# Sequence trunk: S5 state-space layer, GLU, feed-forward blocks and RG-LRU

A Trainium2 kernel in Tile, and a series of changes to it. Each change is traced through the code, then its result is given.

Weights are loaded by DMA, split into a high and a low F32R part by `convert_hi` and `convert_lo`, and multiplied in `mm3` as three products accumulated in PSUM. PSUM is four tags, `mm0` to `mm3`, each with one slot of two banks, and `psum(i)` picks the tag. The S5 part runs inside `with tc.manual_schedule():`, read here as keeping each engine's instructions in code order. A prologue builds parameters, projections and the first operators, and a loop over eight steps `s` then runs states, lags, scans and outputs in a software pipeline. TensorE fills PSUM, ScalarE and VectorE empty it, GpSimd builds the carries, and DRAM tiles re-order rows; the framework's dependencies and the slot counts of the tags order all of them.

## The inputs

The reference program's inputs, by name, type and shape:

~~~text
x_prompt: float32 [1, 512, 1024]
x_sample: float32 [8, 8, 1024]
state_s5_re: float32 [1, 8, 64, 64]
state_s5_im: float32 [1, 8, 64, 64]
state_rg_h: float32 [1, 8, 1024]
state_rg_conv: float32 [1, 8, 3, 1024]
state_ffn_conv: float32 [2, 8, 2, 5632]
meta_tokens: float32 [16, 1024]
s5_w_in: float32 [1, 1024, 1024]
s5_lam_re: float32 [1, 64, 64]
s5_lam_im: float32 [1, 64, 64]
s5_log_step: float32 [1, 64]
s5_b_re: float32 [1, 64, 64, 16]
s5_b_im: float32 [1, 64, 64, 16]
s5_c_re: float32 [1, 64, 16, 64]
s5_c_im: float32 [1, 64, 16, 64]
s5_d: float32 [1, 1024]
s5_w_out: float32 [1, 1024, 2048]
rg_w_in: float32 [1, 1024, 2048]
rg_conv_w: float32 [1, 4, 1024]
rg_conv_b: float32 [1, 1024]
rg_w_gates: float32 [1, 4, 256, 512]
rg_b_gates: float32 [1, 2048]
rg_lam: float32 [1, 1024]
rg_w_out: float32 [1, 1024, 1024]
ffn_w_up: float32 [2, 1024, 5632]
ffn_conv_w: float32 [2, 3, 5632]
ffn_conv_b: float32 [2, 5632]
ffn_w_down: float32 [2, 2816, 1024]
ln_g: float32 [2, 2, 1024]
ln_b: float32 [2, 2, 1024]
~~~

## The kernel

This version passes the check below. Parts that the changes do not touch are left out, as marked.

~~~python
import math
from contextlib import ExitStack
import concourse.bass as bass
import concourse.tile as tile
from concourse import mybir
from concourse.masks import make_identity
F32 = mybir.dt.float32
F32R = mybir.dt.float32r
I32 = mybir.dt.int32
AF = mybir.ActivationFunctionType
ALU = mybir.AluOpType
P = 128
NT = 592
TP = 528
HALF = 296
C0 = 216
DM = 8
FT = 22
NP = 32
CH = 8
NK = 74
KP = 66
ALPHA = 4.0 ** 0.25
EPS = 1e-5
MAGIC = 1.5 * 2.0 ** 23
GROUPS = ((0, 8), (8, 15), (15, 22))
AHEAD = (8, 15)
NQ = 4
NG = 2 * NQ
SHARED = (2, 5, 7)
CENTER = 4
S5_COLS = dict(lre=(0, 32), lim=(32, 64), ls=(64, 96), dsk=(96, 104), sre=(104, 360), sim=(360, 616),
               sst=(616, 1128))
S5_N0, S5_N = 104, 1128
SM_COLS = dict(fcw=(0, 264), fcb=(264, 352), rcw=(352, 384), rcb=(384, 392), bg=(392, 408), lam=(408, 416),
               lng=(416, 448), lnb=(448, 480), h0=(480, 544), rhist=(544, 736))
SM_N = 736
# ... lines 38 to 47 left out
def rg_keys():
    x = lambda n: [("rgin", DM + 2 * n), ("rgin", DM + 2 * n + 1)] if n < 4 else []
    gate = lambda n: [("rgin", 2 * n), ("rgin", 2 * n + 1)] if n < 4 else []
    keys = x(0) + x(1) + gate(0) + [("rgg", 0)]
    for n in range(1, 4):
        keys += x(n + 1) + [("rgg", n)] + gate(n)
    return keys + [("rgout", m) for m in range(DM)]
def trunk(tc, x, xn, s5p, s5bc, smp, fhist, w5i, w5o, wri, wrg, wro, wup, wdn, o_y, o_s5, o_rgh, o_rgc, o_ffc):
    nc = tc.nc
    V, G, A, T = nc.vector, nc.gpsimd, nc.scalar, nc.tensor
    with ExitStack() as ctx:
        cst = ctx.enter_context(tc.tile_pool(name="cst", bufs=1))
        wp = ctx.enter_context(tc.tile_pool(name="wp", bufs=1))
        hlp = ctx.enter_context(tc.tile_pool(name="hlp", bufs=1))
        rp = ctx.enter_context(tc.tile_pool(name="rp", bufs=1))
        RES = [rp.tile([P, NT], F32, name=f"res{m}") for m in range(DM)]
        pp = ctx.enter_context(tc.tile_pool(name="pp", bufs=1, space=bass.MemoryType.PSUM))
        order = [0, 1, 2, 3]
        def psum(i=None):
            i = order[0] if i is None else i
            order.remove(i)
            order.append(i)
            return pp.tile([P, 1024], F32, tag=f"mm{i}", name="mm")
# ... lines 71 to 92 left out
        def load(to):
            while at["load"] < min(to, len(keys)):
                src, kk = source(keys[at["load"]])
                t = wp.tile([P, 8, P], F32, tag="wraw", name="wraw", bufs=3)
                nc.sync.dma_start(t[:, 0:kk, :], src)
                raw[at["load"]] = (t, kk)
                at["load"] += 1
        def convert_hi(to):
            while at["hi"] < min(to, len(keys)):
                t, kk = raw[at["hi"]]
                hi = wp.tile([P, 8, P], F32R, tag="whi", name="whi", bufs=4)
                A.activation(hi[:, 0:kk, :], t[:, 0:kk, :], AF.Copy)
                ready[at["hi"]] = [hi, None]
                at["hi"] += 1
        def convert_lo(to, eng=V):
            while at["conv"] < min(to, len(keys)):
                t, kk = raw.pop(at["conv"])
                hi = ready[at["conv"]][0]
                lo = wp.tile([P, 8, P], F32R, tag="wlo", name="wlo", bufs=4)
                eng.tensor_tensor(lo[:, 0:kk, :], t[:, 0:kk, :], hi[:, 0:kk, :].bitcast(F32), op=ALU.subtract)
                ready[at["conv"]][1] = lo
                at["conv"] += 1
        def pump(load_to, conv_to, eng=V):
            load(load_to)
            while at["conv"] < min(conv_to, len(keys)):
                convert_hi(at["conv"] + 1)
                convert_lo(at["conv"] + 1, eng)
        def weights(key, ahead=True, eng=V):
            i = at["get"]
            assert keys[i] == key, (keys[i], key)
            at["get"] += 1
            if ahead:
                pump(i + 5, i + 3, eng)
            return ready.pop(i)
        def mm3(out, w, k, xh, xl, start, stop):
            hi, lo = w
            T.matmul(out, hi[:, k, :], xh, start=start, stop=False)
            T.matmul(out, hi[:, k, :], xl, start=False, stop=False)
            T.matmul(out, lo[:, k, :], xh, start=False, stop=stop)
        def part(ps, w, srcs, cols, k0=0, k1=None, first=True, last=True, wk=0):
            k1 = len(srcs) if k1 is None else k1
            into(ps[:, C0 + cols[0]:C0 + cols[1]], w, srcs, cols, k0, k1, first, last, wk)
        def into(out, w, srcs, cols, k0, k1, first, last, wk=0):
            c0, c1 = cols
            for k in range(k0, k1):
                xh, xl = srcs[k]
                mm3(out, w, wk + k, xh[:, c0:c1], xl[:, c0:c1], first and k == k0, last and k == k1 - 1)
        def split(src, hi, lo, scols=slice(0, NT)):
            A.activation(hi[:, scols], src[:, scols], AF.Copy)
            V.tensor_tensor(lo[:, scols], src[:, scols], hi[:, scols].bitcast(F32), op=ALU.subtract)
        ident = cst.tile([P, P], F32, name="ident")
        make_identity(nc, ident)
        ones = cst.tile([P, P], F32, name="ones")
        V.memset(ones, 1.0 / 1024.0)
        sm = cst.tile([P, SM_N], F32, name="sm")
# ... lines 148 to 155 left out
        def hlpair():
            return (hlp.tile([P, NT], F32R, tag="hl", name="hi", bufs=16),
                    hlp.tile([P, NT], F32R, tag="hl", name="lo", bufs=16))
        def expm1_steps(pool, src, shape, name, both=True):
            def t(tag, dt=F32):
                return pool.tile(shape, dt, tag=f"ex_{tag}_{shape[1]}", name=f"{name}_{tag}")
# ... lines 162 to 180 left out
            ex = pool.tile(shape, F32, name=f"{name}_ex")
# ... lines 182 to 189 left out
            res = pool.tile(shape, F32, name=f"{name}_em1")
# ... lines 191 to 193 left out
        def expm1(*args):
            g = expm1_steps(*args)
            while True:
                try:
                    next(g)
                except StopIteration as end:
                    return end.value
        FULL = ((0, HALF), (HALF, NT))
        HX = [hlpair() for _ in range(DM)]
        GY, GL, GW = [None] * DM, {}, {}
        def glu_part(m, h, k1, ahead=True):
            if m not in GW:
                GW[m] = (weights(("s5out", m), ahead), weights(("s5out", m + DM), ahead))
            ps, k0 = GL.pop((m, h), None) or (psum(), 0)
            c0, c1 = FULL[h]
            for i, w in enumerate(GW[m]):
                for k in range(k0, k1):
                    mm3(ps[:, 512 * i:512 * i + HALF], w, k, GY[k][0][:, c0:c1], GY[k][1][:, c0:c1], k == 0, k == DM - 1)
            GL[m, h] = ps, k1
        with ExitStack() as c5:
            dp = c5.enter_context(tc.tile_pool(name="dp", bufs=1, space=bass.MemoryType.DRAM))
            s5 = c5.enter_context(tc.tile_pool(name="s5", bufs=1))
            sp0 = s5.tile([P, S5_N0], F32, name="sp0")
            nc.sync.dma_start(sp0, s5p[:, 0:S5_N0])
            sp1 = s5.tile([P, 2, NP, 8], F32, name="sp1")
            bB = s5.tile([P, DM, 2, NQ * 16], F32, name="bB")
            col = lambda n: sp0[:, S5_COLS[n][0]:S5_COLS[n][1]]
            lre, lim, ls, dsk = col("lre"), col("lim"), col("ls"), col("dsk")
            sb = s5.tile([P, 2 * CH - 1, 16], F32, name="lagsb")
            G.memset(sb[:, 0:CH - 1, :], 0.0)
            diag = s5.tile([P, 16], F32, name="diag")
# ... lines 225 to 227 left out
            bsts = [s5.tile([P, 2, NQ, 32], F32, name=f"bst{b}") for b in range(2)]
            for t in bsts:
                G.memset(t, 0.0)
            sel_a, sel_b = (s5.tile([P, NQ, 16, CH], F32, name=f"sel{n}") for n in range(2))
# ... lines 232 to 239 left out
            apr, api, nai = (s5.tile([P, NP, CH + 1], F32, name=f"ap{n}") for n in range(3))
            G.memset(apr[:, :, 0:1], 1.0)
            G.memset(api[:, :, 0:1], 0.0)
            def wide():
                return s5.tile([P, 2, HALF], F32, tag="t", name="t", bufs=4)
            stage = [RES[k] if k < 4 else wide().rearrange("p a t -> p (a t)") for k in range(DM)]
            def split_x(k, h):
                c = slice(HALF * h, HALF * h + HALF)
                nc.sync.dma_start(stage[k][:, c], x[k, :, c])
                A.activation(HX[k][0][:, c], stage[k][:, c], AF.Copy)
                V.tensor_tensor(HX[k][1][:, c], stage[k][:, c], HX[k][0][:, c].bitcast(F32), op=ALU.subtract)
            S = [P, NP]
            cnt = [0]
            def small(shape=None, dt=F32):
                cnt[0] += 1
                if shape is not None:
                    return s5.tile(shape, dt, name=f"pv{cnt[0]}")
                n, slots = cnt[0], NT // NP
                v = RES[DM - 1 - n // slots][:, NP * (n % slots):NP * (n % slots) + NP]
                return v if dt == F32 else v.bitcast(dt)
# ... lines 260 to 263 left out
            def tt(a, b, op, out):
                V.tensor_tensor(out, a, b, op=op)
# ... lines 266 to 343 left out
            bb = s5.tile([P, DM, 2, NQ, 16], F32, name="bb")
            bT = bB.rearrange("p q a c -> p q (a c)")
            aT = s5.tile([P, DM // 2, P], F32, name="aT")
            apw = RES[4][:, 0:512].rearrange("p (q r i j) -> p q r i j", q=DM, r=2, i=NQ)
            def bbar(a0, a1):
                n = a1 - a0
                shape = [P, n, NQ, 16]
                t = wide()
                t1, t2 = (t[:, i, 0:64 * n].rearrange("p (q i h) -> p q i h", q=n, h=16) for i in range(2))
                qv = [v[:, NQ * a0:NQ * a1].rearrange("p (q i) -> p q i", i=NQ)[:, :, :, None].to_broadcast(shape)
                      for v in (qr, qi)]
                br, bi = (bB[:, a0:a1, a].rearrange("p q (i h) -> p q i h", h=16) for a in range(2))
                for (a, b, op), r in zip(((br, bi, ALU.subtract), (bi, br, ALU.add)), range(2)):
                    V.tensor_tensor(t1, a, qv[0], op=ALU.mult)
                    V.tensor_tensor(t2, b, qv[1], op=ALU.mult)
                    V.tensor_tensor(bb[:, a0:a1, r], t1, t2, op=op)
            sm8 = s5.tile([P, 2, NP, 8], F32, name="sm8")
            m8b = m8[:, :, None].to_broadcast([P, NP, 8])
            hold = s5.tile([P, NP, 2, 9], F32, name="hold")
            sxt = [s5.tile([P, 2, NQ, NK + 1], F32, name=f"sx{b}") for b in range(2)]
            for t in sxt:
                G.memset(t[:, :, :, 0:1], 0.0)
            PD = []
            U, XW, CC, BST, VV, BT, TOE = {}, {}, {}, {}, {}, {}, {}
            UT, UD, GD, PJ, PH, D0, ST, FL = {}, {}, {}, {}, {}, {}, {}, {}
            def by_group(dram):
                return dram.rearrange("c t -> (c t)").rearrange("(g p k) -> p g k", g=NG, k=NK)
            def project(m, h):
                if h == 0:
                    UT[m] = (weights(("s5in", m), False), s5.tile([P, NT], F32, tag="ut", name="ut", bufs=2))
                w, ut = UT[m]
                c0, c1 = FULL[h]
                ps = psum((0, 3)[(len(PD) + (m > 4)) % 2])[:, 0:HALF]
                PD.append(m)
                for k in range(DM):
                    mm3(ps, w, k, HX[k][0][:, c0:c1], HX[k][1][:, c0:c1], k == 0, k == DM - 1)
                PJ[m, h] = ps
            def projected(m, h):
                c0, c1 = FULL[h]
                A.activation(UT[m][1][:, c0:c1], PJ.pop((m, h)), AF.Copy)
                if h == 1:
                    UD[m] = dp.tile([P, NT], F32, name=f"ud{m}")
                    nc.scalar.dma_start(UD[m], UT[m][1])
            def fetch_u(q):
                U[q] = s5.tile([P, NG, NK], F32, tag="u", name="u", bufs=3)
                nc.sync.dma_start(U[q], by_group(UD.pop(q)))
            def phases(a):
                n2 = 2 * NQ
                ph = s5.tile([P, NK, n2], I32, tag="ph", name="ph")
                V.tensor_copy(ph[:, 0, :], ph8[:, n2 * a:n2 * a + n2])
                n = 1
                while n < KP:
                    w = min(n, KP - n)
                    V.tensor_tensor(ph[:, n:n + w, :], ph[:, 0:w, :], ph[:, n - 1:n, :].to_broadcast([P, w, n2]),
                                    op=ALU.add)
                    n += w
                V.tensor_copy(ph[:, KP:NK, :], ph[:, 0:1, :].to_broadcast([P, NK - KP, n2]))
                pc = s5.tile([P, NK, n2], I32, tag="t", name="pc", bufs=4)
                V.tensor_tensor(pc.rearrange("p k q -> p (k q)"), ph.rearrange("p k q -> p (k q)"),
                                quarter.to_broadcast([P, NK * n2]), op=ALU.add)
                PH[a] = ph, pc
            def tables(a):
                for t, c in zip(PH.pop(a), (HALF, 0)):
                    for i in range(2):
                        A.activation(RES[2 * a + i][:, c:c + HALF].rearrange("p (q k) -> p q k", q=NQ),
                                     t[:, :, NQ * i:NQ * i + NQ].rearrange("p k i -> p i k"), AF.Sin,
                                     scale=2 * math.pi / 2.0 ** 32)
            def fetch_c(q):
                CC[q] = s5.tile([P, 256], F32, tag="bc", name="bc", bufs=2)
                nc.sync.dma_start(CC[q], s5bc[q, :, 128:384])
            def assemble(q):
                cc = CC[q].rearrange("p (a i g h) -> p a i g h", a=2, g=2, h=16)
                c = s5.tile([P, 2, NQ, 16], F32, tag="cq", name="cq", bufs=2)
                bst = bsts[q % 2]
                for g in range(2):
                    rows = slice(64 * g, 64 * g + 64)
                    A.activation(c[rows, 0], cc[rows, g, :, g, :], AF.Copy)
                    A.activation(c[rows, 1], cc[rows, 1 - g, :, g, :], AF.Copy, scale=-1.0)
                    for r in range(2):
                        A.activation(bst[rows, r, :, 16 * g:16 * g + 16], bb[rows, q, r], AF.Copy)
                CC[q] = c
            def turn(dst, srcs):
                pt = psum(2)
                for n, s_ in enumerate(srcs):
                    T.transpose(pt[:, n * P:(n + 1) * P], s_, ident)
                n = len(srcs)
                A.activation(dst, pt[:, 0:n * P].rearrange("p (n s) -> p n s", n=n), AF.Copy)
            def turn_b(a0, a1):
                turn(bT[:, a0:a1], [bb[:, q].rearrange("p r i h -> p (r i h)") for q in range(a0, a1)])
            def flip_b(q):
                BT[q] = s5.tile([P, 3, NQ * P], F32, tag="bt", name="bt")
                pt = psum(0 if q > 2 else 1).rearrange("p (r c) -> p r c", r=2)
                for i in range(NQ):
                    for r in range(2):
                        rows = slice(64 * r, 64 * r + 64)
                        T.matmul(pt[:, r, i * P:(i + 1) * P], sel_b[rows, i].rearrange("p h j -> p (h j)"),
                                 bT[rows, q, :], start=True, stop=True)
                FL[q] = pt
            def flipped(q):
                pt = FL.pop(q)
                A.activation(BT[q][:, 0:2], pt, AF.Copy)
                A.activation(BT[q][:, 2], pt[:, 1], AF.Copy, scale=-1.0)
            def spread(q):
                XW[q] = pt = psum(2).rearrange("p (r c) -> p r c", r=2)
                for i in range(NQ):
                    for r in range(2):
                        rows = slice(32 * (q % 2 * 2 + r), 32 * (q % 2 * 2 + r) + 32)
                        T.matmul(pt[:, r, i * P:(i + 1) * P], sel_a[rows, i].rearrange("p h j -> p (h j)"),
                                 aT[rows, q // 2, :], start=True, stop=True)
            def operators(q):
                b3, pt = BT.pop(q), XW[q]
                XW[q] = s5.tile([P, 2, 2, NQ * P], F32, tag="xw", name="xw")
                for r, part in enumerate((b3[:, 0:2], b3[:, 0:3:2])):
                    V.tensor_tensor(XW[q][:, r], part, pt[:, r:r + 1, :].to_broadcast([P, 2, NQ * P]), op=ALU.mult)
            def carries(q):
                c = CC[q]
                VV[q] = v = s5.tile([P, 4, NQ, CH, 16], F32, tag="v", name="v", bufs=2)
                sh = [P, NQ, CH, 16]
                for m, (a, b) in enumerate(((0, apr), (1, api), (0, nai), (1, apr))):
                    G.tensor_tensor(v[:, m], c[:, a, :, None, :].to_broadcast(sh),
                                    b[:, NQ * q:NQ * q + NQ, 1:CH + 1, None].to_broadcast(sh), op=ALU.mult)
            def lags(q):
                v, c, bst = VV[q], CC.pop(q), bsts[q % 2]
                pl = psum(0 if q < DM - 1 else 2)
                for n in range(2):
                    for i in range(NQ):
                        T.matmul(pl[32 * i:32 * i + 32, 0:16], bst[:, n, i, :], c[:, n, i, :], start=n == 0, stop=n == 1)
                for n in range(4):
                    for i in range(NQ):
                        T.matmul(pl[32 * i:32 * i + 32, 16:P], bst[:, n // 2, i, :],
                                 v[:, n, i, 0:CH - 1, :].rearrange("p d h -> p (d h)"), start=n == 0, stop=n == 3)
                BST[q] = pl
            def windows(q):
                pl = BST.pop(q)
                A.activation(sb[:, CH:2 * CH - 1, :].rearrange("p d h -> p (d h)"), pl[:, 16:P], AF.Copy)
                V.scalar_tensor_tensor(sb[:, CH - 1, :], diag, dsk[:, q:q + 1], pl[:, 0:16],
                                       op0=ALU.mult, op1=ALU.add)
                TOE[q] = dp.tile([NG, P, P], F32, name=f"td{q}")
                src = bass.AP(tensor=sb.tensor, offset=sb.offset, ap=[sb.ap[0], [16, CH], [1, P]])
                nc.sync.dma_start(TOE[q].rearrange("g (h j) c -> (g h) j c", j=CH), src)
            def fetch_lags(q):
                lagged = s5.tile([P, NG, P], F32, tag="lagged", name="lagged", bufs=2)
                nc.sync.dma_start(lagged, TOE[q].rearrange("g p c -> p g c"))
                TOE[q] = lagged
            def decays(q):
                d0 = s5.tile([P, NQ, NK], F32, tag="d0", name="d0")
                A.activation(d0, m8[:, NQ * q:NQ * q + NQ, None].to_broadcast([P, NQ, NK]), AF.Copy)
                G.memset(d0[:, :, 0:1], 0.0)
                G.memset(d0[:, :, KP:NK], 0.0)
                D0[q] = d0
            def states(q):
                u, x_ = U[q], XW.pop(q)
                pb, pt = [], psum(1)
                for n, terms in enumerate(((x_[:, 0, 0], x_[:, 1, 1]), (x_[:, 1, 0], x_[:, 0, 1]))):
                    ps = pt[:, 512 * n:512 * n + HALF]
                    for i in range(NQ):
                        for t, w in enumerate(terms):
                            for g in range(2):
                                T.matmul(ps[64 * g:64 * g + 64, NK * i:NK * i + NK],
                                         w[:, P * i + 64 * g:P * i + 64 * g + 64], u[:, 2 * i + g, :],
                                         start=t == 0, stop=t == 1)
                    pb.append(ps)
                ST[q] = pb
            both = [P, 2, HALF]
            def scans(q):
                cs_ = RES[q].rearrange("p (a t) -> p a t", a=2)
                a, b = (v[:, None, :].to_broadcast(both) for v in ST.pop(q))
                m1, m2 = wide(), wide()
                V.tensor_tensor(m1, a, cs_, op=ALU.mult)
                V.tensor_tensor(m2, b, cs_, op=ALU.mult)
                V.tensor_tensor(m1[:, 0], m1[:, 0], m2[:, 1], op=ALU.add)
                V.tensor_tensor(m1[:, 1], m2[:, 0], m1[:, 1], op=ALU.subtract)
                v = m1.rearrange("p a (q k) -> p a q k", q=NQ)[:, :, :, KP:NK]
                V.tensor_tensor(v, v, sm8[:, :, NQ * q:NQ * q + NQ, :], op=ALU.add)
                d0 = D0.pop(q).rearrange("p q k -> p (q k)")
                for r in range(2):
                    V.tensor_tensor_scan(m1[:, r], d0, m1[:, r], 0.0, ALU.mult, ALU.add)
                ST[q] = m1, m2
            def turned(q):
                cs_ = RES[q].rearrange("p (a t) -> p a t", a=2)
                m1, m2 = ST.pop(q)
                m3 = wide()
                V.tensor_tensor(m2, m1[:, 0:1].to_broadcast(both), cs_, op=ALU.mult)
                V.tensor_tensor(m3, m1[:, 1:2].to_broadcast(both), cs_, op=ALU.mult)
                sx = sxt[q % 2]
                quad = lambda t: t.rearrange("p (q k) -> p q k", q=NQ)
                V.tensor_tensor(sx[:, 0, :, 1:NK + 1], quad(m2[:, 0]), quad(m3[:, 1]), op=ALU.subtract)
                V.tensor_tensor(sx[:, 1, :, 1:NK + 1], quad(m2[:, 1]), quad(m3[:, 0]), op=ALU.add)
            def ends(q):
                sx, n = sxt[q % 2], slice(NQ * q, NQ * q + NQ)
                A.activation(hold[:, n].rearrange("p n r s -> p r n s"), sx[:, :, :, KP:NK + 1], AF.Copy)
                A.activation(sx[:, :, :, KP:NK], sp1[:, :, n, :], AF.Copy)
            def outputs(q):
                v, toe, u, sx = VV.pop(q), TOE.pop(q), U.pop(q), sxt[q % 2]
                gu = s5.tile([P, NG, NK], F32, tag="gu", name="gu", bufs=2)
                pt = psum(3)
                ps = [pt[:, 512 * g:512 * g + HALF] for g in range(2)]
                at_ = lambda g, i: ps[g][:, NK * i:NK * i + NK]
                for i in range(NQ):
                    for m in range(4):
                        for g in range(2):
                            rows = slice(64 * g, 64 * g + 64)
                            T.matmul(at_(g, i), v[rows, m, i].rearrange("p d h -> p (d h)"), sx[rows, m // 2, i, 0:NK],
                                     start=i + m == 0, stop=False, skip_group_check=True)
                for i in range(NQ):
                    for g in range(2):
                        T.matmul(at_(g, i), toe[:, 2 * i + g, :], u[:, 2 * i + g, :], start=False, stop=True,
                                 skip_group_check=True)
                gv = gu.rearrange("p (i g) k -> p i g k", g=2)
                for g in range(2):
                    A.activation(gv[:, :, g, :], ps[g].rearrange("p (i k) -> p i k", i=NQ), AF.Gelu_apprx_tanh)
                GD[q] = dp.tile([P, NT], F32, name=f"gd{q}")
                nc.scalar.dma_start(by_group(GD[q]), gu)
            def fetch_gy(q):
                gd = by_group(GD.pop(q)).rearrange("(j h) g k -> g h j k", j=CH)
                for g in range(NG):
                    nc.sync.dma_start(RES[q][16 * g:16 * g + 16, :].rearrange("p (j k) -> p j k", j=CH), gd[g])
            def run(f, q, *a):
                if 0 <= q < DM:
                    f(q, *a)
            def residual(m0, m1):
                for m in range(m0, m1):
                    nc.sync.dma_start(RES[m], xn[m])
            def gy_views(q):
                return RES[q].rearrange("p (j k) -> p k j", j=CH), [t.rearrange("p (k j) -> p k j", j=CH) for t in GY[q]]
            def gy_hi(q):
                GY[q] = hlpair()
                gy, (hi, lo) = gy_views(q)
                A.activation(hi, gy, AF.Copy)
            def gy_lo(q):
                gy, (hi, lo) = gy_views(q)
                V.tensor_tensor(lo, gy, hi.bitcast(F32), op=ALU.subtract)
            def split_gy(q):
                gy_hi(q)
                gy_lo(q)
            ahead = parameters()
            def some(n):
                for _ in range(n):
                    next(ahead, None)
            def convert_next():
                convert_hi(at["conv"] + 1)
                convert_lo(at["conv"] + 1)
            def projection(m, h):
                project(m, h)
                projected(m, h)
            with tc.manual_schedule():
                some(24)
                for k in range(DM):
                    split_x(k, 0)
                    if k == 0:
                        load(1)
                        convert_next()
                    some(1)
                    if k == 3:
                        load(2)
                project(0, 0)
                convert_next()
                project(1, 0)
                for k in range(DM):
                    split_x(k, 1)
                    some(2)
                load(3)
                nc.sync.dma_start(bB, s5bc[:, :, 0:128].rearrange("q p (a c) -> p q a c", a=2))
                projected(0, 0)
                project(0, 1)
                projected(1, 0)
                some(20)
                convert_next()
                load(4)
                nc.sync.dma_start(sp1, s5p[:, S5_COLS["sre"][0]:S5_COLS["sim"][1]].rearrange(
                    "p (r n s) -> p r n s", r=2, s=8))
                load(5)
                fetch_c(0)
                fetch_c(1)
                project(1, 1)
                projected(0, 1)
                some(20)
                convert_next()
                some(200)
                projected(1, 1)
                projection(2, 0)
                bbar(0, 2)
                projection(2, 1)
                load(6)
                turn(aT, [apw[:, 2 * n:2 * n + 2].rearrange("p q r i j -> p (q r i j)") for n in range(DM // 2)])
                turn_b(0, 2)
                convert_next()
                project(3, 0)
                flip_b(0)
                projected(3, 0)
                flipped(0)
                spread(0)
                phases(0)
                operators(0)
                convert_next()
                load(8)
                project(3, 1)
                fetch_u(0)
                tables(0)
                assemble(0)
                carries(0)
                decays(0)
                projected(3, 1)
                G.tensor_tensor(sm8[:, 0], sp1[:, 0], m8b, op=ALU.mult)
                G.tensor_tensor(sm8[:, 1], sp1[:, 1], m8b, op=ALU.mult)
                bbar(2, 5)
                assemble(1)
                flip_b(1)
                flipped(1)
                convert_next()
                fetch_c(2)
                nc.sync.dma_start(sm, smp)
                projection(4, 0)
                turn_b(2, 5)
                projection(4, 1)
                for s in range(DM):
                    last = s == DM - 1
                    run(ends, s - 1)
                    run(fetch_u, s + 1)
                    run(fetch_c, s + 3)
                    load(min(at["conv"] + 3, 12))
                    if 1 < s < DM - 1:
                        flipped(s + 1)
                    if at["conv"] < 12:
                        convert_hi(at["conv"] + 1)
                    states(s)
                    lags(s)
                    scans(s)
                    windows(s)
                    run(assemble, s + 2)
                    run(gy_hi, s - 3)
                    run(decays, s + 1)
                    if not last:
                        spread(s + 1)
                        operators(s + 1)
                    fetch_lags(s)
                    if s == 0:
                        projection(5, 0)
                        convert_next()
                        projection(5, 1)
                    if s == 1:
                        projection(7, 0)
                    run(outputs, s - 1)
                    run(fetch_gy, s - 2)
                    turned(s)
                    run(carries, s + 1)
                    if s == 1:
                        projection(7, 1)
                    run(flip_b, s + 2)
                    if at["conv"] < 12:
                        convert_lo(at["hi"])
                    if s == 0:
                        flipped(2)
                        phases(1)
                        tables(1)
                        convert_next()
                        projection(6, 0)
                        bbar(5, 8)
                        phases(2)
                        tables(2)
                        projection(6, 1)
                        turn_b(5, 8)
                        phases(3)
                        tables(3)
                    run(gy_lo, s - 3)
                    if s == 6:
                        GL[0, 0] = psum(0), 0
                        glu_part(0, 0, 4, False)
                a, b = DM - 2, DM - 1
                while at["conv"] < 12:
                    convert_next()
                glu_part(0, 0, 5, False)
                GL[0, 1] = psum(1), 0
                glu_part(0, 1, 5, False)
                ends(b)
                split_gy(a - 1)
                fetch_gy(a)
                residual(0, 4)
                outputs(b)
                load(15)
                GL[1, 0] = psum(2), 0
                glu_part(1, 0, 6, False)
                glu_part(0, 0, 6, False)
                glu_part(0, 1, 6, False)
                fetch_gy(b)
                split_gy(a)
                GL[1, 1] = psum(3), 0
                glu_part(1, 1, 6, False)
                for m in range(2):
                    for h in range(2):
                        glu_part(m, h, b, False)
                st = s5.tile([P, NP, 2, 9], F32, tag="gu", name="st", bufs=2)
                for r in range(2):
                    for g in range(2):
                        A.activation(st[64 * r:64 * r + 64, :, g, :], hold[64 * g:64 * g + 64, :, r, :], AF.Copy)
                nc.sync.dma_start(o_s5, st.rearrange("p n g s -> p (n g) s"))
                residual(4, 7)
                split_gy(b)
                residual(7, 8)
        wk = ctx.enter_context(tc.tile_pool(name="wk", bufs=1))
        def tmp():
            return wk.tile([P, NT], F32, tag="tmp", name="tmp", bufs=11)
        def hltiles():
            return [(wk.tile([P, NT], F32R, tag="hb", name="hi", bufs=16),
                     wk.tile([P, NT], F32R, tag="hb", name="lo", bufs=16)) for _ in range(DM)]
        def stat(tag):
            return wk.tile([P, NT], F32, tag=tag, name=tag)
        class Norm:
            def __init__(self, i, scale=1.0):
                self.i, self.eps = i, scale * EPS
                self.s1, self.s2, self.last, self.rest = stat("s1"), stat("s2"), None, i > 0
            def add(self, m, c):
                cs_ = slice(*c)
# ... lines 757 to 767 left out
            def mean(self, c):
                self.total(self.pst[:, 0:c[1] - c[0]], self.s1, RES[DM - 1], c)
            def square(self, c):
                self.total(self.pst[:, 512:512 + c[1] - c[0]], self.s2, self.last, c)
            def total(self, out, s, last, c):
                cs_ = slice(*c)
                rest = c[1] == NT and self.rest
                T.matmul(out, ones, s[:, cs_], start=True, stop=not rest)
                if rest:
                    T.matmul(out, ones, last[:, cs_], start=False, stop=True)
# ... lines 778 to 793 left out
                def center(n):
                    for m in left[:n]:
                        V.tensor_tensor(RES[m][:, cs_], RES[m][:, cs_], mu, op=ALU.subtract)
                    del left[:n]
# ... lines 798 to 823 left out
            def low(self, m, c, hl):
                cs_ = slice(*c)
                hi, lo = hl[m]
                V.scalar_tensor_tensor(lo[:, cs_], RES[m][:, cs_], lnb[:, self.i, m:m + 1], hi[:, cs_].bitcast(F32),
                                       op0=ALU.add, op1=ALU.subtract)
            def applied(self, c, hl, out, between=None):
                for m in range(DM + 1):
                    if m < DM:
                        self.apply(m, c, hl, out)
                    if m and hl is not None:
                        self.low(m - 1, c, hl)
                    for f in (between or {}).get(m, ()):
                        f()
            def offsets(self, c0):
                for m in range(DM):
                    z = RES[m][:, c0:NT]
                    later.append((z, lnb[:, self.i, m:m + 1]))
        later = []
        def catch_up(n):
            for z, bm in later[:n]:
                G.tensor_scalar(z, z, bm, None, op0=ALU.add)
            del later[:n]
# ... lines 846 to 853 left out
            def pair(i, h):
                if slots is not None and i < 2:
                    ps = psum()
                    for j in (0, 1):
                        slots[end[i + 2 * j], h] = ps[:, 512 * j:512 * j + cols[h][1] - cols[h][0]]
# ... lines 859 to 881 left out
                def second(i):
                    evac(end[i], 1)
                    if tail == 4 and i == 1:
                        prod(end[3], 1, 0, n)
# ... lines 886 to 917 left out
        def whole(slots, m, cols):
            ps = psum()
            for h, (c0, c1) in enumerate(cols):
                slots[m, h] = ps[:, C0 + c0:C0 + c1]
            slots[m, None] = ps[:, C0 + cols[0][0]:C0 + cols[1][1]]
        scr = cst.tile([P, 1], F32, name="scr")
        V.memset(scr, 1.0)
        def convert(to, eng=V):
            convert_hi(to)
            convert_lo(to, eng)
        norm = Norm(0, 4.0)
        def glu_prod(m, h, k0, k1, ahead=True):
            if (m, h) == (1, 0):
                pump(16, 14)
            glu_part(m, h, k1, ahead)
        def glu_evac(m, h):
            ps = GL.pop((m, h))[0]
            cs_ = slice(HALF * h, HALF * h + HALF)
            t = tmp()
            A.activation(t[:, cs_], ps[:, 512:512 + HALF], AF.Tanh, scale=0.5)
            V.scalar_tensor_tensor(t[:, cs_], t[:, cs_], 1.0, ps[:, 0:HALF], op0=ALU.add, op1=ALU.mult)
            V.scalar_tensor_tensor(RES[m][:, cs_], RES[m][:, cs_], 2.0 * ALPHA, t[:, cs_], op0=ALU.mult, op1=ALU.add)
            norm.add(m, FULL[h])
# ... lines 941 to 946 left out
        def ffn(l, *args):
            with tc.tile_pool(name=f"ff{l}", bufs=1) as fp:
                return ffn_in(fp, l, *args)
        def ffn_in(fp, l, HL, u0, d0, i_norm, hl_out, opened, nxt, out):
            uc = ((u0, HALF), (HALF, NT))
            dc = ((d0, HALF), (HALF, NT))
            hist = fp.tile([P, 2 * FT, 8, 2], F32, name="hist")
# ... lines 954 to 956 left out
            th = fp.tile([P, 2 * FT, 8], F32, name="th")
# ... lines 958 to 961 left out
            stg = fp.tile([P, 2 * FT, 9, 2], F32, name="stg")
            acts = {}
            ups = dict(zip((0, FT, 1), opened))
            def conv(m):
                ps, _ = ups.pop(m)
                X = lambda a, b: ps[:, C0 + a:C0 + b]
# ... lines 968 to 981 left out
            def finish_pair(q, av):
# ... lines 983 to 985 left out
                if q in AHEAD:
                    pair = tuple(fp.tile([P, NT], F32R, tag="act", name="act", bufs=4) for _ in range(2))
# ... lines 988 to 1002 left out
            for g, (k0, k1) in enumerate(GROUPS):
# ... lines 1004 to 1010 left out
                def prod(m, h, k0, k1, ahead=True, src=src, g=g, held=held, slots=slots, n=n):
                    if m not in held:
                        held[m] = weights(("down", l, g, m), ahead)
                    into(slots[m, h], held[m], src, dc[h], k0, k1, k0 == 0, k1 == n)
                def evac(m, h=None, g=g, slots=slots):
                    c0, c1 = dc[h] if h is not None else (d0, NT)
                    z = RES[m][:, c0:c1]
                    X = slots.pop((m, h))
# ... lines 1019 to 1045 left out
        PLAN = {"late": lambda: convert_hi(at["conv"] + 2),
# ... lines 1047 to 1050 left out
        sc = lambda name, n: wk.tile([P, n], F32, name=name)
# ... lines 1052 to 1069 left out
        hc = wk.tile([P, DM, 8, 3], F32, name="hc")
# ... lines 1071 to 1077 left out
        rgc = wk.tile([P, DM, 9, 3], F32, name="rgc")
        rgh = wk.tile([P, DM, 9], F32, name="rgh")
        rgs = ExitStack()
        rg = rgs.enter_context(tc.tile_pool(name="rg", bufs=1))
        YH, XC, GT = [], {}, {}
        gcols = ((U1, HALF), (HALF, NT))
        def rg_x(m, ps):
            X = lambda a, b: ps[:, C0 + a:C0 + b]
            w = [rcw[:, m, k:k + 1] for k in range(4)]
            xc = rg.tile([P, NT], F32, tag="xc", name="xc", bufs=4)
# ... lines 1088 to 1097 left out
            hi = rg.tile([P, NT], F32R, tag="xs", name="xhi", bufs=8)
            lo = rg.tile([P, NT], F32R, tag="xs", name="xlo", bufs=8)
            split(xc, hi, lo)
            XC[m] = (xc, hi, lo)
        def rg_gate(m, ps):
            gt = rg.tile([P, NT], F32, tag="gt", name="gt", bufs=3)
            A.activation(gt[:, U1:NT], ps[:, C0 + U1:C0 + NT], AF.Gelu_apprx_tanh)
            GT[m] = gt
        def rg_lru(n):
# ... lines 1107 to 1109 left out
            for m in (2 * n, 2 * n + 1):
# ... lines 1111 to 1135 left out
                ini = wk.tile([P, 8], F32, tag="ini", name="ini", bufs=2)
# ... lines 1137 to 1143 left out
        def rg_out(n, hs):
            for m, t in zip((2 * n, 2 * n + 1), hs):
                (V if n else G).tensor_tensor(t[:, U1:NT], t[:, U1:NT], GT[m][:, U1:NT], op=ALU.mult)
                yh, yl = hlpair()
                split(t, yh, yl, slice(U1, NT))
                YH.append((yh, yl))
        first = dict(zip((DM, DM + 1, DM + 2), opened))
        def rg_pair(n, base, cols, done):
            for m in (2 * n, 2 * n + 1) if n < 4 else ():
                if base + m in first:
                    ps, _ = first.pop(base + m)
                else:
                    ps, w = psum(), weights(("rgin", base + m))
                    for c in cols:
                        part(ps, w, HL2, c)
                done(m, ps)
# ... lines 1160 to 1171 left out
        def ro_prod(m, h, k0, k1, ahead=True):
            if m not in held:
                held[m] = weights(("rgout", m), ahead)
            into(slots[m, h], held[m], YH, gcols[h], k0, k1, k0 == 0, k1 == DM)
        def ro_evac(m, h):
            c0, c1 = gcols[h]
            z = RES[m][:, c0:c1]
            V.scalar_tensor_tensor(z, z, ALPHA, slots.pop((m, h)), op0=ALU.mult, op1=ALU.add)
            norm.add(m, gcols[h])
# ... lines 1181 to 1195 left out
        def out_tile(m, c):
            n = c[1] - c[0]
            if m % 2 == 0:
                pairs[m // 2, c] = tmp()[:, 0:2 * n].rearrange("p (m t) -> p m t", m=2)
            return pairs[m // 2, c][:, m % 2]
        def store_out(m, c):
            nc.sync.dma_start(o_y[m - 1:m + 1, :, c[0] - 16:c[1] - 16].rearrange("m p t -> p m t"),
                              pairs.pop((m // 2, c)))
        ffn(1, HL3, U1, 16, 3, False, opened, (), out_tile)
def kernel(**inputs):
# ... lines 1206 to 1209 left out
    E = 1024
# ... lines 1211 to 1213 left out
    def tiled(w):
        k, m = w.shape
        return w.reshape(k // P, P, m // P, P).transpose(2, 1, 0, 3)
    def state(v):
        return v.reshape(NP, P, -1).transpose(1, 0, 2).reshape(P, -1)
    def stacked(re, im):
        return np.concatenate([re, im], 1).transpose(1, 0, 2)
# ... lines 1221 to 1232 left out
    def chan(v):
        v = v.reshape(v.shape[:-1] + (-1, P))
        return np.moveaxis(v, -1, 0)
# ... lines 1236 to 1256 left out
    for n, v in ins.items():
        v = np.ascontiguousarray(v)
        arrays[f"in_{n}"] = v
        args.append(nc.dram_tensor(f"in_{n}", v.shape, mybir.dt.from_np(v.dtype), kind="ExternalInput").ap())
    for n, s in outs.items():
        args.append(nc.dram_tensor(n, s, F32, kind="ExternalOutput").ap())
# ... lines 1263 to 1275 left out
~~~

## The check

Each version is built for the chip and then run in the instruction-level simulator with its race detector on. The run must end, and the outputs must be finite and agree with the reference within bounds. A version can fail by a data race (a PSUM bank conflict among them), a semaphore race, a deadlock, NaN or inf, wrong values, a read of memory that it has not written, or a refusal by the build. The simulator fills memory that was never written with NaN and refuses most reads of bytes that still belong to an earlier tile. Tile gives a tile its slot at its first write; tiles of one tag take their slots in the order in which the code first writes them, while other ready work may be reordered; a deadlock over slots is found when the kernel is built.

## Change 1, to the kernel above

This one passes the check and is taken as given; a later change starts from it.

~~~diff
--- before.py
+++ after.py
@@ -363,7 +363,6 @@
             sxt = [s5.tile([P, 2, NQ, NK + 1], F32, name=f"sx{b}") for b in range(2)]
             for t in sxt:
                 G.memset(t[:, :, :, 0:1], 0.0)
-            PD = []
             U, XW, CC, BST, VV, BT, TOE = {}, {}, {}, {}, {}, {}, {}
             UT, UD, GD, PJ, PH, D0, ST, FL = {}, {}, {}, {}, {}, {}, {}, {}
             def by_group(dram):
@@ -373,8 +372,7 @@
                     UT[m] = (weights(("s5in", m), False), s5.tile([P, NT], F32, tag="ut", name="ut", bufs=2))
                 w, ut = UT[m]
                 c0, c1 = FULL[h]
-                ps = psum((0, 3)[(len(PD) + (m > 4)) % 2])[:, 0:HALF]
-                PD.append(m)
+                ps = psum(3 if h else 0)[:, 0:HALF]
                 for k in range(DM):
                     mm3(ps, w, k, HX[k][0][:, c0:c1], HX[k][1][:, c0:c1], k == 0, k == DM - 1)
                 PJ[m, h] = ps
@@ -432,7 +430,7 @@
                 turn(bT[:, a0:a1], [bb[:, q].rearrange("p r i h -> p (r i h)") for q in range(a0, a1)])
             def flip_b(q):
                 BT[q] = s5.tile([P, 3, NQ * P], F32, tag="bt", name="bt")
-                pt = psum(0 if q > 2 else 1).rearrange("p (r c) -> p r c", r=2)
+                pt = psum(0).rearrange("p (r c) -> p r c", r=2)
                 for i in range(NQ):
                     for r in range(2):
                         rows = slice(64 * r, 64 * r + 64)
@@ -557,7 +555,7 @@
             def fetch_gy(q):
                 gd = by_group(GD.pop(q)).rearrange("(j h) g k -> g h j k", j=CH)
                 for g in range(NG):
-                    nc.sync.dma_start(RES[q][16 * g:16 * g + 16, :].rearrange("p (j k) -> p j k", j=CH), gd[g])
+                    (nc.sync, nc.scalar)[g % 2].dma_start(RES[q][16 * g:16 * g + 16, :].rearrange("p (j k) -> p j k", j=CH), gd[g])
             def run(f, q, *a):
                 if 0 <= q < DM:
                     f(q, *a)
@@ -593,64 +591,61 @@
                     if k == 0:
                         load(1)
                         convert_next()
-                    some(1)
+                    some(2)
                     if k == 3:
                         load(2)
                 project(0, 0)
                 convert_next()
-                project(1, 0)
                 for k in range(DM):
                     split_x(k, 1)
-                    some(2)
+                    some(3)
+                nc.sync.dma_start(bB, s5bc[:, :, 0:128].rearrange("q p (a c) -> p q a c", a=2))
                 load(3)
-                nc.sync.dma_start(bB, s5bc[:, :, 0:128].rearrange("q p (a c) -> p q a c", a=2))
+                nc.sync.dma_start(sp1, s5p[:, S5_COLS["sre"][0]:S5_COLS["sim"][1]].rearrange(
+                    "p (r n s) -> p r n s", r=2, s=8))
+                load(4)
                 projected(0, 0)
                 project(0, 1)
-                projected(1, 0)
-                some(20)
                 convert_next()
-                load(4)
-                nc.sync.dma_start(sp1, s5p[:, S5_COLS["sre"][0]:S5_COLS["sim"][1]].rearrange(
-                    "p (r n s) -> p r n s", r=2, s=8))
-                load(5)
                 fetch_c(0)
                 fetch_c(1)
-                project(1, 1)
+                load(5)
                 projected(0, 1)
-                some(20)
+                some(15)
+                projection(1, 0)
+                some(10)
+                projection(1, 1)
                 convert_next()
+                load(6)
                 some(200)
-                projected(1, 1)
+                bbar(0, 2)
                 projection(2, 0)
-                bbar(0, 2)
-                projection(2, 1)
-                load(6)
                 turn(aT, [apw[:, 2 * n:2 * n + 2].rearrange("p q r i j -> p (q r i j)") for n in range(DM // 2)])
                 turn_b(0, 2)
                 convert_next()
-                project(3, 0)
+                load(7)
+                phases(0)
+                projection(2, 1)
                 flip_b(0)
-                projected(3, 0)
                 flipped(0)
                 spread(0)
-                phases(0)
                 operators(0)
+                fetch_u(0)
+                tables(0)
+                projection(3, 0)
                 convert_next()
                 load(8)
-                project(3, 1)
-                fetch_u(0)
-                tables(0)
                 assemble(0)
                 carries(0)
-                decays(0)
-                projected(3, 1)
                 G.tensor_tensor(sm8[:, 0], sp1[:, 0], m8b, op=ALU.mult)
                 G.tensor_tensor(sm8[:, 1], sp1[:, 1], m8b, op=ALU.mult)
+                decays(0)
+                projection(3, 1)
+                convert_next()
+                flip_b(1)
+                flipped(1)
                 bbar(2, 5)
                 assemble(1)
-                flip_b(1)
-                flipped(1)
-                convert_next()
                 fetch_c(2)
                 nc.sync.dma_start(sm, smp)
                 projection(4, 0)
@@ -679,7 +674,6 @@
                     fetch_lags(s)
                     if s == 0:
                         projection(5, 0)
-                        convert_next()
                         projection(5, 1)
                     if s == 1:
                         projection(7, 0)
@@ -687,8 +681,6 @@
                     run(fetch_gy, s - 2)
                     turned(s)
                     run(carries, s + 1)
-                    if s == 1:
-                        projection(7, 1)
                     run(flip_b, s + 2)
                     if at["conv"] < 12:
                         convert_lo(at["hi"])
@@ -705,6 +697,8 @@
                         turn_b(5, 8)
                         phases(3)
                         tables(3)
+                    if s == 1:
+                        projection(7, 1)
                     run(gy_lo, s - 3)
                     if s == 6:
                         GL[0, 0] = psum(0), 0
~~~

## Change 2, to the kernel above

~~~diff
--- before.py
+++ after.py
@@ -457,11 +457,11 @@
                     V.tensor_tensor(XW[q][:, r], part, pt[:, r:r + 1, :].to_broadcast([P, 2, NQ * P]), op=ALU.mult)
             def carries(q):
                 c = CC[q]
-                VV[q] = v = s5.tile([P, 4, NQ, CH, 16], F32, tag="v", name="v", bufs=2)
-                sh = [P, NQ, CH, 16]
+                VV[q] = v = s5.tile([P, 4, NQ, 16, CH], F32, tag="v", name="v", bufs=2)
+                sh = [P, NQ, 16, CH]
                 for m, (a, b) in enumerate(((0, apr), (1, api), (0, nai), (1, apr))):
-                    G.tensor_tensor(v[:, m], c[:, a, :, None, :].to_broadcast(sh),
-                                    b[:, NQ * q:NQ * q + NQ, 1:CH + 1, None].to_broadcast(sh), op=ALU.mult)
+                    G.tensor_tensor(v[:, m], c[:, a, :, :, None].to_broadcast(sh),
+                                    b[:, NQ * q:NQ * q + NQ, None, 1:CH + 1].to_broadcast(sh), op=ALU.mult)
             def lags(q):
                 v, c, bst = VV[q], CC.pop(q), bsts[q % 2]
                 pl = psum(0 if q < DM - 1 else 2)
@@ -471,7 +471,7 @@
                 for n in range(4):
                     for i in range(NQ):
                         T.matmul(pl[32 * i:32 * i + 32, 16:P], bst[:, n // 2, i, :],
-                                 v[:, n, i, 0:CH - 1, :].rearrange("p d h -> p (d h)"), start=n == 0, stop=n == 3)
+                                 v[:, n, i, :, 0:CH - 1].rearrange("p h d -> p d h"), start=n == 0, stop=n == 3)
                 BST[q] = pl
             def windows(q):
                 pl = BST.pop(q)
@@ -482,9 +482,14 @@
                 src = bass.AP(tensor=sb.tensor, offset=sb.offset, ap=[sb.ap[0], [16, CH], [1, P]])
                 nc.sync.dma_start(TOE[q].rearrange("g (h j) c -> (g h) j c", j=CH), src)
             def fetch_lags(q):
-                lagged = s5.tile([P, NG, P], F32, tag="lagged", name="lagged", bufs=2)
+                lagged = s5.tile([P, NG, P], F32, tag="lagged", name="lagged")
                 nc.sync.dma_start(lagged, TOE[q].rearrange("g p c -> p g c"))
                 TOE[q] = lagged
+            def toeplitz(q):
+                toe = s5.tile([P, NG, P], F32, tag="toe", name="toe")
+                A.activation(toe.rearrange("p g (h d) -> p g h d", h=16),
+                             TOE[q].rearrange("p g (d h) -> p g h d", d=CH), AF.Copy)
+                TOE[q] = toe
             def decays(q):
                 d0 = s5.tile([P, NQ, NK], F32, tag="d0", name="d0")
                 A.activation(d0, m8[:, NQ * q:NQ * q + NQ, None].to_broadcast([P, NQ, NK]), AF.Copy)
@@ -543,7 +548,7 @@
                     for m in range(4):
                         for g in range(2):
                             rows = slice(64 * g, 64 * g + 64)
-                            T.matmul(at_(g, i), v[rows, m, i].rearrange("p d h -> p (d h)"), sx[rows, m // 2, i, 0:NK],
+                            T.matmul(at_(g, i), v[rows, m, i].rearrange("p h d -> p (h d)"), sx[rows, m // 2, i, 0:NK],
                                      start=i + m == 0, stop=False, skip_group_check=True)
                 for i in range(NQ):
                     for g in range(2):
@@ -555,9 +560,7 @@
                 GD[q] = dp.tile([P, NT], F32, name=f"gd{q}")
                 nc.scalar.dma_start(by_group(GD[q]), gu)
             def fetch_gy(q):
-                gd = by_group(GD.pop(q)).rearrange("(j h) g k -> g h j k", j=CH)
-                for g in range(NG):
-                    nc.sync.dma_start(RES[q][16 * g:16 * g + 16, :].rearrange("p (j k) -> p j k", j=CH), gd[g])
+                nc.sync.dma_start(RES[q], GD.pop(q))
             def run(f, q, *a):
                 if 0 <= q < DM:
                     f(q, *a)
@@ -666,11 +669,17 @@
                         flipped(s + 1)
                     if at["conv"] < 12:
                         convert_hi(at["conv"] + 1)
+                    if last:
+                        lags(s)
+                        windows(s)
                     states(s)
-                    lags(s)
+                    if not last:
+                        lags(s)
                     scans(s)
-                    windows(s)
+                    if not last:
+                        windows(s)
                     run(assemble, s + 2)
+                    run(toeplitz, s - 1)
                     run(gy_hi, s - 3)
                     run(decays, s + 1)
                     if not last:
@@ -712,21 +721,23 @@
                 a, b = DM - 2, DM - 1
                 while at["conv"] < 12:
                     convert_next()
+                ends(b)
                 glu_part(0, 0, 5, False)
-                GL[0, 1] = psum(1), 0
-                glu_part(0, 1, 5, False)
-                ends(b)
-                split_gy(a - 1)
+                gy_hi(a - 1)
                 fetch_gy(a)
                 residual(0, 4)
+                toeplitz(b)
                 outputs(b)
+                gy_lo(a - 1)
                 load(15)
+                GL[0, 1] = psum(1), 0
+                glu_part(0, 1, 6, False)
                 GL[1, 0] = psum(2), 0
                 glu_part(1, 0, 6, False)
                 glu_part(0, 0, 6, False)
-                glu_part(0, 1, 6, False)
+                gy_hi(a)
                 fetch_gy(b)
-                split_gy(a)
+                gy_lo(a)
                 GL[1, 1] = psum(3), 0
                 glu_part(1, 1, 6, False)
                 for m in range(2):
~~~

The change stores `v` with channel before offset, adds a `toeplitz` copy that permutes the lag columns, makes `fetch_gy` one plain DMA, and reorders the last step and tail. Two things are to be checked: whether `v`, `toe`, `GD` and `RES` agree on row order while `sb` keeps its own, and whether single-slot `lagged` and `toe` are fully read before their next first write.

`carries` fills `v` as `[P, 4, NQ, 16, CH]`, so the `"p h d -> p (h d)"` view in `outputs` sends channel h, offset d to PSUM row 8h + d. `toeplitz` copies column 16d + h of `TOE[q]` to column 8h + d of `toe`, so both matmul groups address the same rows. `by_group(GD[q])` puts that row of group g at element 9472g + 74(8h + d) + k, which equals 592(16g + h) + 74d + k: row 16g + h, column 74d + k, the `(j k)` order that `gy_views` reads from `RES[q]`. `lags` reads `v` through `"p h d -> p d h"`, 7 × 16 = 112 values in the old order, so `sb` is unchanged.

In step s, `toeplitz(s - 1)` reads the one `lagged` slot before `fetch_lags(s)` writes it. `outputs(s - 1)` reads `toe` in that step, and `toeplitz(s)` comes a step later; after the loop `toeplitz(b)` follows `outputs(6)`.

In step 7 `lags` takes `mm2` after `operators(7)` read it in step 6. The tail takes `mm1`, `mm2` and `mm3` after `scans(7)`, `windows(7)` and `outputs(b)`.

Verdict: it passes the check.

Result: the version passed the check.

## Change 3, on top of change 1

~~~diff
--- before.py
+++ after.py
@@ -462,7 +462,7 @@
                                     b[:, NQ * q:NQ * q + NQ, 1:CH + 1, None].to_broadcast(sh), op=ALU.mult)
             def lags(q):
                 v, c, bst = VV[q], CC.pop(q), bsts[q % 2]
-                pl = psum(0 if q < DM - 1 else 2)
+                pl = psum(2)
                 for n in range(2):
                     for i in range(NQ):
                         T.matmul(pl[32 * i:32 * i + 32, 0:16], bst[:, n, i, :], c[:, n, i, :], start=n == 0, stop=n == 1)
@@ -657,21 +657,20 @@
                     run(fetch_u, s + 1)
                     run(fetch_c, s + 3)
                     load(min(at["conv"] + 3, 12))
-                    if 1 < s < DM - 1:
+                    if s + 1 < DM and s:
                         flipped(s + 1)
                     if at["conv"] < 12:
                         convert_hi(at["conv"] + 1)
-                    states(s)
-                    lags(s)
-                    scans(s)
-                    windows(s)
                     run(assemble, s + 2)
                     run(gy_hi, s - 3)
-                    run(decays, s + 1)
-                    if not last:
+                    states(s)
+                    scans(s)
+                    if last:
+                        lags(s)
+                        windows(s)
+                    else:
                         spread(s + 1)
                         operators(s + 1)
-                    fetch_lags(s)
                     if s == 0:
                         projection(5, 0)
                         projection(5, 1)
@@ -680,12 +679,16 @@
                     run(outputs, s - 1)
                     run(fetch_gy, s - 2)
                     turned(s)
-                    run(carries, s + 1)
+                    run(decays, s + 1)
+                    if not last:
+                        run(carries, s + 1)
+                        lags(s)
+                        windows(s)
+                    fetch_lags(s)
                     run(flip_b, s + 2)
                     if at["conv"] < 12:
                         convert_lo(at["hi"])
                     if s == 0:
-                        flipped(2)
                         phases(1)
                         tables(1)
                         convert_next()
~~~

The change moves `lags` to `mm2` and, except in the last step, after `carries(s + 1)`, runs `assemble(s + 2)` before `states(s)`, and leaves `flipped(2)` to the next step. Two things are to be checked: whether `bsts` and the `cq` tile of `s` stay intact until `lags(s)` reads them, and whether `flip_b(2)`'s `mm0` tile is released before `projection(6, 0)` needs `mm0`.

`assemble(2)` now stands in step 0 ahead of `states(0)`. Its `A.activation(c[rows, 0], ...)` is the first write of a third `cq` tile, and the tag has `bufs=2`. Both slots are held, by `CC[0]` and `CC[1]` from the prologue. `CC[0]` has its last reads in `lags(0)`, which is now written after `carries(1)`; `CC[1]` is needed until `lags(1)` in step 1. So `assemble(2)` waits for `lags(0)`.

`lags(0)` also reads `bsts[0]`. `assemble(2)`, with 2 % 2 = 0, writes `bsts[0]` earlier in the code, so `lags(0)` depends on those writes. They follow the waiting activation on `A`, and the Trainium skill's page "PSUM — Partial Sum Buffer" states that ScalarE's queue is strict FIFO. `assemble(2)` waits for `lags(0)` and `lags(0)` for `assemble(2)`: the circle is closed. Even with a free slot, `lags(0)` would read `bb` of 2 in place of 0.

`flip_b(2)` holds `mm0` until `flipped(2)` in step 1, while `projected(6, 0)` precedes that on `A`: a second circle over `mm0`. It is not reached, because `flip_b(2)` follows `lags(0)` on `T`. The build finds the deadlock.

Verdict: it deadlocks.

Result: the version deadlocked.

~~~text
DeadlockException: Deadlock detected!
Tile cq_775 (needed by I-776, InstActivation from kernel.py::418) is waiting for a slot of tag 'cq' (without tag= or offset=, a tile's tag is its name) of pool 's5' (bufs=2); all of that tag's slots are held by cq_622, cq_693.
If the tiles on a line above must be live at the same time, raise bufs= for their tag or give some of them another tag.
  line 1260, in kernel: with tile.TileContext(nc) as tc:
~~~

## Change 4, to the kernel above

~~~diff
--- before.py
+++ after.py
@@ -373,7 +373,7 @@
                     UT[m] = (weights(("s5in", m), False), s5.tile([P, NT], F32, tag="ut", name="ut", bufs=2))
                 w, ut = UT[m]
                 c0, c1 = FULL[h]
-                ps = psum((0, 3)[(len(PD) + (m > 4)) % 2])[:, 0:HALF]
+                ps = psum((0, 3)[len(PD) % 2])[:, 0:HALF]
                 PD.append(m)
                 for k in range(DM):
                     mm3(ps, w, k, HX[k][0][:, c0:c1], HX[k][1][:, c0:c1], k == 0, k == DM - 1)
@@ -432,7 +432,7 @@
                 turn(bT[:, a0:a1], [bb[:, q].rearrange("p r i h -> p (r i h)") for q in range(a0, a1)])
             def flip_b(q):
                 BT[q] = s5.tile([P, 3, NQ * P], F32, tag="bt", name="bt")
-                pt = psum(0 if q > 2 else 1).rearrange("p (r c) -> p r c", r=2)
+                pt = psum(0 if q > 1 else 1).rearrange("p (r c) -> p r c", r=2)
                 for i in range(NQ):
                     for r in range(2):
                         rows = slice(64 * r, 64 * r + 64)
@@ -679,7 +679,6 @@
                     fetch_lags(s)
                     if s == 0:
                         projection(5, 0)
-                        convert_next()
                         projection(5, 1)
                     if s == 1:
                         projection(7, 0)
@@ -687,8 +686,6 @@
                     run(fetch_gy, s - 2)
                     turned(s)
                     run(carries, s + 1)
-                    if s == 1:
-                        projection(7, 1)
                     run(flip_b, s + 2)
                     if at["conv"] < 12:
                         convert_lo(at["hi"])
@@ -705,6 +702,8 @@
                         turn_b(5, 8)
                         phases(3)
                         tables(3)
+                    if s == 1:
+                        projection(7, 1)
                     run(gy_lo, s - 3)
                     if s == 6:
                         GL[0, 0] = psum(0), 0
~~~

The change makes `project` alternate `mm0` and `mm3` without the late swap, moves `flip_b(2)` to `mm0`, drops one `convert_next`, and runs `projection(7, 1)` after `flip_b(3)`. Two things are to be checked: whether every `mm0` and `mm3` tile is evacuated before the next tile of its tag is first written, and whether each projection's `whi` and `wlo` are converted before `weights` hands them out.

`PD` grows by one per `project` call, so even calls take `mm0` and odd calls `mm3`. The first four are (0, 0), (1, 0), (0, 1), (1, 1); `projected(0, 0)` precedes the third and `projected(1, 0)` the fourth. From m = 2 on, h = 0 is `mm0` and h = 1 is `mm3`, with `projected` behind each. `flip_b(0)` and `flip_b(1)` use `mm1`, emptied by `flipped` before `states(0)`. On `mm0`, step 0 runs `lags(0)` with `windows(0)`, `projection(5, 0)`, `flip_b(2)` with `flipped(2)`, `projection(6, 0)`. Step 1 runs `lags(1)` with `windows(1)`, `projection(7, 0)`, `flip_b(3)`, read by `flipped(3)` at the head of step 2. `projection(7, 1)` takes `mm3` after the Gelu reads of `outputs(0)` and before `outputs(1)`.

The prologue calls `convert_next()` seven times, completing weights 0 to 6, so `projection(5, ...)` and `projection(6, ...)` are served. In step 0 `convert_hi` makes the high part of weight 7 and `convert_lo(at["hi"])` its low part, ahead of `projection(7, 0)` in step 1. With four slots, weight 11 in step 3 follows the last use of weight 7.

Verdict: it passes the check.

Result: the version passed the check.
